# A change to a kernel

A Trainium2 kernel in Tile. Each change is traced through the code before it is run; then its result is given, and at the end why.

## The inputs

From the reference program:

~~~python
D_MODEL = 2048
BATCH = 1
SEQ = 256
DEPTH = 1
CHUNK = 64
PLE_DIM = 256
D_CONV = D_MODEL
CONV_WIDTH = 3
RET_HEADS = 8
RET_DK = D_MODEL // RET_HEADS
RET_DV = 2 * RET_DK
RET_QK = RET_HEADS * RET_DK
RET_V = RET_HEADS * RET_DV
D_FF = -(-8 * D_MODEL // (3 * 256)) * 256
ROPE_BASE = 10000.0
EPS = 1e-6
SPLITS = (D_CONV, D_CONV, D_CONV, RET_QK, RET_QK, RET_V, RET_V, D_MODEL, D_MODEL)
N_IN = sum(SPLITS)
kernel_name = "hybrid_shortconv_retention_block"
_first_inputs = setup_inputs
_narrow_inputs = setup_inputs
_drawn_inputs = setup_inputs
def setup_inputs(seed: int = 0) -> dict:
    key = jax.random.key(seed)
    ks = jax.random.split(key, 18)
    f32 = jnp.float32
    def w(k, shape, fan_in):
        return jax.random.normal(k, shape, f32) * (fan_in ** -0.5)
    def gain(k, shape):
        return 1.0 + 0.01 * jax.random.normal(k, shape, f32)
    return {
        "x": jax.random.normal(ks[0], (BATCH, SEQ, D_MODEL), f32),
        "p": jax.random.normal(ks[1], (DEPTH, BATCH, SEQ, PLE_DIM), f32),
        "g_mix": gain(ks[2], (DEPTH, D_MODEL)),
        "w_in": w(ks[3], (DEPTH, D_MODEL, N_IN), D_MODEL),
        "conv_w": w(ks[4], (DEPTH, CONV_WIDTH, D_CONV), CONV_WIDTH),
        "w_conv_out": w(ks[5], (DEPTH, D_CONV, D_MODEL), D_CONV),
        "g_ret": gain(ks[6], (DEPTH, RET_V)),
        "w_ret_out": w(ks[7], (DEPTH, RET_V, D_MODEL), RET_V),
        "w_o": w(ks[8], (DEPTH, D_MODEL, D_MODEL), D_MODEL),
        "g_ffn": gain(ks[9], (DEPTH, D_MODEL)),
        "w_ffn_in": w(ks[10], (DEPTH, D_MODEL, 2 * D_FF), D_MODEL),
        "w_ffn_out": w(ks[11], (DEPTH, D_FF, D_MODEL), D_FF),
        "g_ple": gain(ks[12], (DEPTH, D_MODEL)),
        "w_ple_gate": w(ks[13], (DEPTH, D_MODEL, D_MODEL), D_MODEL),
        "w_ple_proj": w(ks[14], (DEPTH, PLE_DIM, D_MODEL), PLE_DIM),
        "g_final": gain(ks[15], (D_MODEL,)),
    }
def setup_inputs(seed=0):
    import zlib
    import numpy as np
    out = dict(_first_inputs(seed))
    spreads = {}
    factors = {}
    for name, (base, spread) in spreads.items():
        noise = np.random.default_rng([zlib.crc32(name.encode()), seed]).standard_normal(out[name].shape)
        drawn = base * np.exp(spread * noise) if base else spread * noise
        out[name] = __import__('jax').numpy.asarray(drawn.astype(out[name].dtype))
    for name, factor in factors.items():
        out[name] = (out[name] * factor).astype(out[name].dtype)
    return out
def setup_inputs(seed=0):
    out = dict(_narrow_inputs(seed))
    wider = {'g_mix': 6.05, 'g_ret': 12.0, 'g_ffn': 10.32, 'g_ple': 12.0, 'g_final': 6.19}
    for name, times in wider.items():
        mean = out[name].mean()
        out[name] = (mean + times * (out[name] - mean)).astype(out[name].dtype)
    return out
def setup_inputs(seed=0):
    import zlib
    import numpy as np
    out = dict(_drawn_inputs(seed))
    spreads = {}
    factors = {'g_ple': 3.283}
    for name, (base, spread) in spreads.items():
        noise = np.random.default_rng([zlib.crc32(name.encode()), seed]).standard_normal(out[name].shape)
        drawn = base * np.exp(spread * noise) if base else spread * noise
        out[name] = __import__('jax').numpy.asarray(drawn.astype(out[name].dtype))
    for name, factor in factors.items():
        out[name] = (out[name] * factor).astype(out[name].dtype)
    return out
~~~

## The kernel

This version passes the check below. Parts that the changes do not touch are left out, as marked.

~~~python
from contextlib import ExitStack
from functools import partial
import numpy as np
import concourse.bass as bass
import concourse.tile as tile
from concourse import mybir
from concourse._compat import with_exitstack
from concourse.masks import make_identity
F32 = mybir.dt.float32
F32R = mybir.dt.float32r
AF = mybir.ActivationFunctionType
ALU = mybir.AluOpType
P = 128
D = 2048
S = 256
NT = S // P
PLE = 256
HEADS = 8
DK = 256
DV = 512
CHUNK = 64
D_FF = 5632
EPS = 1e-6
# ... lines 24 to 29 stand in the diff
C_RG = C_RV + HEADS * DV
C_GC = C_RG + HEADS * DV
C_GR = C_GC + D
G_MIX, G_FFN, G_PLE, G_CONV, G_RET = 0, 16, 32, 48, 96
def shape_constants():
    f32 = np.float32
    half = DK // 2
    inv = np.power(f32(ROPE_BASE), -np.arange(half, dtype=f32) / f32(half)).astype(f32)
    ang = np.arange(S, dtype=f32)[:, None] * inv[None, :]
    rope = np.stack([np.cos(ang), np.sin(ang)], axis=1).astype(f32)
    gamma = 1.0 - 2.0 ** (-5.0 - np.arange(HEADS))
    n, m = np.arange(S)[None, :], np.arange(S)[:, None]
# ... lines 42 to 46 left out
def block_kernel(
    ctx: ExitStack,
    tc: tile.TileContext,
    x: bass.AP,
    p: bass.AP,
    g_mix: bass.AP,
    w_in: bass.AP,
    conv_w: bass.AP,
    w_conv_out: bass.AP,
    g_ret: bass.AP,
    w_ret_out: bass.AP,
    w_o: bass.AP,
    g_ffn: bass.AP,
    w_ffn_in: bass.AP,
    w_ffn_out: bass.AP,
    g_ple: bass.AP,
    w_ple_gate: bass.AP,
    w_ple_proj: bass.AP,
    g_final: bass.AP,
    rope: bass.AP,
    masks: bass.AP,
    out: bass.AP,
):
# ... lines 70 to 87 stand in the diff
    def group_done():
        for item in waiting:
            item[0] -= 1
        while waiting and min(item[0] for item in waiting) <= 0:
            i = next(i for i, item in enumerate(waiting) if item[0] <= 0)
            waiting.pop(i)[1]()
    gains = const.tile([P, P], F32, name="gains")
    gains_in = small.tile([P, P], F32, name="gains_in", bufs=1)
    mix_in = small.tile([G_FFN, P], F32, name="mix_in", bufs=1)
# ... lines 97 to 101 left out
    warm = small.tile([P, NT], F32, name="warm", bufs=1)
    nc.scalar.activation(out=warm, in_=minus_half, func=AF.Sigmoid)
    warm_ps = aux("warm_ps")
    for i in range(16):
        nc.tensor.transpose(out=warm_ps[:, 0, :P], in_=ident, identity=ident)
    def transposed(src, j0, name):
        pt = aux(name)
        for t in range(NT):
            for j in range(2):
                nc.tensor.transpose(
                    out=pt[:, j, t * P : (t + 1) * P],
                    in_=src[:, t, (j0 + j) * P : (j0 + j + 1) * P],
# ... lines 114 to 120 stand in the diff
        for j0 in range(0, nk, 2):
            pt = transposed(src, j0, f"{name}_t{j0}")
            if gain is None:
                nc.scalar.copy(out=hi[:, j0 : j0 + 2, :], in_=pt)
                nc.vector.tensor_tensor(
                    out=lo[:, j0 : j0 + 2, :], in0=pt, in1=hi[:, j0 : j0 + 2, :].bitcast(F32), op=ALU.subtract
                )
            else:
                for j in range(2):
                    g = gains[:, gain + j0 + j : gain + j0 + j + 1]
                    nc.scalar.activation(out=hi[:, j0 + j, :], in_=pt[:, j, :], func=AF.Copy, scale=g)
                    nc.vector.scalar_tensor_tensor(
                        out=lo[:, j0 + j, :],
                        in0=pt[:, j, :],
                        scalar=g,
                        in1=hi[:, j0 + j, :].bitcast(F32),
# ... lines 137 to 143 stand in the diff
            at, jn = 0, min(step, kn - j)
            for w, c0, cn in pieces:
                nc.sync.dma_start(
                    out=raw[:, j : j + jn, at : at + cn],
                    in_=w[(k0 + j) * P : (k0 + j + jn) * P, c0 : c0 + cn].rearrange("(c p) n -> p c n", p=P),
# ... lines 149 to 160 stand in the diff
        return parts
    def products(ps, left, right, t, first, last):
        (xh, xl), (wh, wl) = left, right
        ts = slice(t * P, (t + 1) * P)
        nc.tensor.matmul(out=ps, lhsT=xh[:, ts], rhs=wh, start=first, stop=False)
# ... lines 166 to 172 stand in the diff
            kn = min(KG, nk - k0)
            raw = load(pieces, k0, kn, name) if loaded is None else loaded[k0 // KG]
            parts = split(raw, kn, name)
            for j in range(kn):
                for t in range(NT):
                    products(ps[t], lhs[k0 + j], parts[j], t, k0 + j == 0, k0 + j == nk - 1)
            group_done()
        return ps
    def rsqrt(r, var, scale, name, bias=EPS):
        n = r.shape[1]
        v, h, y, e = (
            small.tile([P, NT], F32, tag=f"{name}_{x}", name=f"{name}_{x}")[:, :n] for x in ("v", "h", "y", "e")
        )
        nc.vector.tensor_scalar(out=v, in0=var, scalar1=scale, scalar2=bias, op0=ALU.mult, op1=ALU.add)
        nc.gpsimd.tensor_tensor(out=y, in0=v, in1=minus_half[:, :n], op=ALU.pow)
        nc.vector.tensor_scalar(out=h, in0=v, scalar1=-0.5, scalar2=None, op0=ALU.mult)
        if n == 1:
            nc.vector.scalar_tensor_tensor(out=e, in0=y, scalar=h, in1=y, op0=ALU.mult, op1=ALU.mult)
# ... lines 191 to 194 left out
    class RowScale:
        def __init__(self, name, chunks=D // W):
            self.name = name
            self.parts = const.tile([P, NT, chunks], F32, name=f"{name}_parts")
            self.r = const.tile([P, NT], F32, name=f"{name}_r")
        def add(self, src, n, tiles=range(NT)):
            for t in tiles:
                junk = small.tile([P, W], F32, tag="junk", name="junk", bufs=1)
                nc.scalar.activation(
                    out=junk[:, : src.shape[2]],
                    in_=src[:, t, :],
                    func=AF.Square,
                    accum_out=self.parts[:, t, n : n + 1],
                )
        def done(self):
            s = small.tile([P, NT], F32, tag="ssum", name="ssum")
            nc.vector.reduce_sum(s, self.parts, axis=mybir.AxisListType.X)
            rsqrt(self.r, s, 1.0 / D, "rms")
            return [self.r[:, t : t + 1] for t in range(NT)]
        def so_far(self, t, n):
            s = small.tile([P, 1], F32, tag="part", name="part")
            nc.vector.reduce_sum(s, self.parts[:, t, :n], axis=mybir.AxisListType.X)
            nc.vector.tensor_scalar(out=s, in0=s, scalar1=1.0 / D, scalar2=EPS, op0=ALU.mult, op1=ALU.add)
            return s
# ... lines 219 to 225 stand in the diff
        t = blk([P, NT, W], F32, f"x_in{n}")
        step = W // 2 if n == 0 else W
# ... lines 228 to 241 stand in the diff
    r1 = rows1.done()
    for row, src in (
        (G_FFN, g_ffn),
        (G_PLE, g_ple),
        (G_CONV, conv_w.rearrange("a t d -> a (t d)")),
        (G_RET, g_ret),
    ):
        n = src.shape[1] // P
        nc.sync.dma_start(out=gains_in[row : row + n, :], in_=src[0].rearrange("(c p) -> c p", p=P))
    nc.vector.memset(gains_in[:G_FFN, :], 0.0)
    rope_sb = const.tile([P, NT, 2, DK // 2], F32, name="rope_sb")
    nc.sync.dma_start(out=rope_sb, in_=rope.rearrange("(t p) a f -> p t a f", p=P))
    def ready_gains():
        gains_ps = aux("gains_ps")
# ... lines 256 to 329 stand in the diff
        for i, m in enumerate((1, 0)):
            ms = slice(m * P, (m + 1) * P)
            for d in range(2):
                (qh, ql), (kh, kl) = qkT[d], qkT[2 + d]
                for n, (kk, qq) in enumerate(((kh, qh), (kh, ql), (kl, qh))):
                    nc.tensor.matmul(
                        out=sc[:, i, :], lhsT=kk[:, ms], rhs=qq, start=d == n == 0, stop=d == 1 and n == 2
                    )
        pr = small.tile([P, 3 * P], F32, tag="pr", name=f"pr{h}", bufs=1)
        ph = small.tile([P, 3 * P], F32R, tag="ph", name=f"ph{h}", bufs=1)
        pl = small.tile([P, 3 * P], F32R, tag="pl", name=f"pl{h}", bufs=1)
        nc.vector.tensor_tensor(
            out=pr, in0=sc.rearrange("p a n -> p (a n)")[:, P:], in1=mask, op=ALU.mult
        )
        nc.scalar.copy(out=ph, in_=pr)
        nc.vector.tensor_tensor(out=pl, in0=pr, in1=ph.bitcast(F32), op=ALU.subtract)
        return ph, pl
    def mix_values(h, ph, pl, vh, vl, on):
# ... lines 348 to 354 stand in the diff
                    nc.tensor.matmul(
                        out=o,
                        lhsT=pp[:, bs],
                        rhs=vv[:, m, :],
                        start=i == n == 0,
                        stop=i == len(blocks) - 1 and n == 2,
                    )
            bn = small.tile([P, 6], F32, tag="bn", name="bn")
            nc.vector.bn_stats(out=bn, in_=o)
            nc.vector.bn_aggr(out=stats[:, t, :], in_=bn)
            o_ps.append(o)
        rstd = small.tile([P, NT], F32, tag="rstd", name=f"rstd{h}")
        rsqrt(rstd, stats[:, :, 1], 1.0, "gn")
        for t in range(NT):
            nc.vector.tensor_scalar(
                out=on[:, t, :],
                in0=o_ps[t],
                scalar1=stats[:, t, 0:1],
                scalar2=rstd[:, t : t + 1],
                op0=ALU.subtract,
                op1=ALU.mult,
# ... lines 376 to 389 stand in the diff
            ab = blk([P, 2, 4, P], F32, f"ab{h}_{t}")
            for which in range(2):
                nc.vector.scalar_tensor_tensor(
                    out=ab[:, which],
                    in0=ps[t].rearrange("p (g f) -> p g f", f=P),
                    scalar=r1[t],
                    in1=rope_sb[:, t, which, :].unsqueeze(1).broadcast_to([P, 4, P]),
                    op0=ALU.mult,
                    op1=ALU.mult,
# ... lines 399 to 402 left out
            nc.vector.tensor_tensor(
                out=o4[:, :, 0, :], in0=a4[:, :, 0, :], in1=b4[:, :, 1, :], op=ALU.subtract
            )
            nc.vector.tensor_tensor(out=o4[:, :, 1, :], in0=a4[:, :, 1, :], in1=b4[:, :, 0, :], op=ALU.add)
        qkT = []
        later(2, partial(turn_qk, h, qk, qkT))
        ps = project(hT, D // P, [(w_in[0], C_RV + h * DV, DV)], f"v{h}")
        vh = blk([P, NT, W], F32R, f"vh{h}")
        vl = blk([P, NT, W], F32R, f"vl{h}")
        for t in range(NT):
            nc.scalar.activation(out=vh[:, t, :], in_=ps[t], func=AF.Copy, scale=r1[t])
            nc.vector.scalar_tensor_tensor(
                out=vl[:, t, :],
                in0=ps[t],
                scalar=r1[t],
                in1=vh[:, t, :].bitcast(F32),
# ... lines 419 to 493 stand in the diff
        nc.scalar.activation(out=y[:, t, :], in_=pg, func=AF.Sigmoid, scale=r3[t])
        nc.vector.tensor_tensor(out=y[:, t, :], in0=pp, in1=y[:, t, :], op=ALU.mult)
        nc.vector.tensor_tensor(out=y[:, t, :], in0=y[:, t, :], in1=part[:, t, :], op=ALU.add)
        rows4.add(y, n, [t])
    last = D // W - 1
    for n in range(last):
        pg = project(h3T, D // P, [(w_ple_gate[0], n * W, W)], f"pg{n}")
        if n == 0:
            r3 = rows3.done()
        gf = blk([P, W], F32, f"gf{n}")
        nc.sync.dma_start(out=gf, in_=g_final[n * W : (n + 1) * W].partition_broadcast(P))
        pp = project(pT, PLE // P, [(w_ple_proj[0], n * W, W)], f"pp{n}")
        y = blk([P, NT, W], F32, f"x3_{n}")
        x3.append(y)
        for t in range(NT):
            embed(t, n, pg[t], pp[t], y, x2[n])
            nc.vector.tensor_tensor(out=y[:, t, :], in0=y[:, t, :], in1=gf, op=ALU.mult)
    gf = blk([P, W], F32, f"gf{last}")
    nc.sync.dma_start(out=gf, in_=g_final[last * W :].partition_broadcast(P))
    pp = project(pT, PLE // P, [(w_ple_proj[0], last * W, W)], f"pp{last}")
    parts = []
    for k0 in range(0, D // P, KG):
        raw = load([(w_ple_gate[0], last * W, W)], k0, KG, f"pg{last}_{k0}")
        parts += split(raw, KG, f"pg{last}_{k0}", pool=blk_pool)
    y = blk([P, NT, W], F32, f"x3_{last}")
# ... lines 519 to 525 stand in the diff
            embed(t, last + i, pg, pp[t][:, half], y[:, :, half], x2[last][:, :, half])
            if i == 0:
                s = rows4.so_far(t, last + 1)
        r4 = rows4.done_with(t, last + 1, s)
        ends = [(z, None) for z in x3] + [(y, gf)]
        for n, (z, g) in enumerate(ends):
            z = z[:, t, :]
            if g is not None:
                nc.vector.scalar_tensor_tensor(out=z, in0=z, scalar=r4, in1=g, op0=ALU.mult, op1=ALU.mult)
            elif n == 0:
                nc.vector.tensor_scalar(out=z, in0=z, scalar1=r4, scalar2=None, op0=ALU.mult)
            else:
                nc.scalar.activation(out=z, in_=z, func=AF.Copy, scale=r4)
            nc.sync.dma_start(out=out_v[:, t, n * W : (n + 1) * W], in_=z)
_INS = [
    "x", "p", "g_mix", "w_in", "conv_w", "w_conv_out", "g_ret", "w_ret_out", "w_o",
    "g_ffn", "w_ffn_in", "w_ffn_out", "g_ple", "w_ple_gate", "w_ple_proj", "g_final",
]
def kernel(**inputs):
# ... lines 545 to 550 left out
    for name, value in given:
        a = np.ascontiguousarray(value)
        arrays[f"in_{name}_dram"] = a
        args.append(
            nc.dram_tensor(f"in_{name}_dram", a.shape, mybir.dt.from_np(a.dtype), kind="ExternalInput").ap()
        )
    args.append(nc.dram_tensor("out_0_dram", (1, S, D), F32, kind="ExternalOutput").ap())
# ... lines 558 to 561 left out
~~~

## The check

Each version is built for the chip and then run in the instruction-level simulator with its race detector on. The run must end, and the outputs must be finite and agree with the reference within bounds. A version can fail by a data race, a semaphore race, a deadlock, NaN or inf, wrong values, a read of memory that it has not written, or a refusal by the build. The simulator fills memory that was never written with NaN and refuses most reads of bytes that still belong to an earlier tile. Tile gives a tile its slot at its first write; tiles of one tag take their slots in the order in which the code first writes them, while other ready work may be reordered; a deadlock over slots is found when the kernel is built.

## Change 1, to the kernel above

~~~diff
--- before.py
+++ after.py
@@ -24,6 +24,9 @@
 ROPE_BASE = 10000.0
 W = 512
 KG = 4
+NBLK = 28
+FAST3 = (False, True, False, True, False, True, False, False)
+FAST4 = (False, True, False, True, True, False, True, False)
 C_B, C_C, C_V = 0, D, 2 * D
 C_Q, C_K = 3 * D, 4 * D
 C_RV = 5 * D
@@ -70,18 +73,20 @@
     nc = tc.nc
     PSUM = bass.MemoryType.PSUM
     const = ctx.enter_context(tc.tile_pool(name="const", bufs=1))
-    blk_pool = ctx.enter_context(tc.tile_pool(name="blk", bufs=36))
+    small = ctx.enter_context(tc.tile_pool(name="small", bufs=2))
+    blk_pool = ctx.enter_context(tc.tile_pool(name="blk", bufs=NBLK))
+    diff_pool = ctx.enter_context(tc.tile_pool(name="diff", bufs=4))
     raw_pool = ctx.enter_context(tc.tile_pool(name="raw", bufs=4))
-    split_pool = ctx.enter_context(tc.tile_pool(name="split", bufs=3))
-    small = ctx.enter_context(tc.tile_pool(name="small", bufs=2))
-    ps_mm = ctx.enter_context(tc.tile_pool(name="ps_mm", bufs=4, space=PSUM))
-    ps_aux = ctx.enter_context(tc.tile_pool(name="ps_aux", bufs=4, space=PSUM))
+    part_pool = ctx.enter_context(tc.tile_pool(name="part", bufs=6))
+    ps_pool = ctx.enter_context(tc.tile_pool(name="ps", bufs=8, space=PSUM))
     x_v = x[0].rearrange("(t p) n -> p t n", p=P)
     out_v = out[0].rearrange("(t p) n -> p t n", p=P)
     def blk(shape, dtype, name):
         return blk_pool.tile(shape, dtype, tag="blk", name=name)
     def aux(name):
-        return ps_aux.tile([P, 2, S], F32, tag="aux", name=name)
+        return ps_pool.tile([P, 2, S], F32, tag="ps", name=name)
+    def bank(name):
+        return ps_pool.tile([P, W], F32, tag="ps", name=name)
     waiting = []
     def later(groups, fn):
         waiting.append([groups, fn])
@@ -114,7 +119,7 @@
                     identity=ident,
                 )
         return pt
-    def transposed_split(src, name, gain=None, wide=W):
+    def transposed_split(src, name, gain=None, wide=W, forms=None, tiles=None):
         nk = wide // P
         hi = blk([P, nk, S], F32R, f"{name}_hi")
         lo = blk([P, nk, S], F32R, f"{name}_lo")
@@ -137,7 +142,108 @@
                         op0=ALU.mult,
                         op1=ALU.subtract,
                     )
-        return [(hi[:, j, :], lo[:, j, :]) for j in range(nk)]
+        turned = [(hi[:, j, :], lo[:, j, :]) for j in range(nk)]
+        if tiles is not None:
+            tiles.append((hi, lo))
+        if forms is not None:
+            further_forms(hi, lo, *forms, name)
+        return turned
+    t1, t2 = slice(0, P), slice(P, 2 * P)
+    def further_forms(hi, lo, forms, fast, name):
+        stt = nc.vector.scalar_tensor_tensor
+        tt = nc.vector.tensor_tensor
+        for j0 in range(0, hi.shape[1], 2):
+            i = len(forms)
+            if not any(fast[i:]):
+                forms.append(None)
+                continue
+            js = slice(j0, j0 + 2)
+            a = small.tile([P, 2, S], F32, tag="form_a", name=f"{name}_a", bufs=1)
+            tt(out=a, in0=hi[:, js, :].bitcast(F32), in1=lo[:, js, :].bitcast(F32), op=ALU.add)
+            n = 4 if fast[i] else 2
+            mix = small.tile([P, 4, P], F32, tag="form_m", name=f"{name}_m", bufs=1)[:, :n, :]
+            if fast[i]:
+                a11, a12, a21, a22 = a[:, 0, t1], a[:, 1, t1], a[:, 0, t2], a[:, 1, t2]
+                stt(out=mix[:, 0, :], in0=a21, scalar=-1.0, in1=a22, op0=ALU.mult, op1=ALU.subtract)
+                stt(out=mix[:, 1, :], in0=mix[:, 0, :], scalar=-1.0, in1=a11, op0=ALU.mult, op1=ALU.subtract)
+                tt(out=mix[:, 2, :], in0=a11, in1=a21, op=ALU.subtract)
+                tt(out=mix[:, 3, :], in0=a12, in1=mix[:, 1, :], op=ALU.subtract)
+                more = blk([P, 2, 4, P], F32R, f"{name}_s")
+            else:
+                tt(out=mix, in0=a[:, :, t1], in1=a[:, :, t2], op=ALU.subtract)
+                more = diff_pool.tile([P, 2, 2, P], F32R, tag="diff", name=f"{name}_d")
+            nc.scalar.copy(out=more[:, 0], in_=mix)
+            tt(out=more[:, 1], in0=mix, in1=more[:, 0].bitcast(F32), op=ALU.subtract)
+            forms.append([(more[:, 0, k, :], more[:, 1, k, :]) for k in range(n)])
+    def thrice(ps, stat, mov, first, last):
+        (xh, xl), (wh, wl) = stat, mov
+        nc.tensor.matmul(out=ps, lhsT=xh, rhs=wh, start=first, stop=False)
+        nc.tensor.matmul(out=ps, lhsT=xh, rhs=wl, start=False, stop=False)
+        nc.tensor.matmul(out=ps, lhsT=xl, rhs=wh, start=False, stop=last)
+    def product_group(lhs, forms, fast, w, c1, c2, name):
+        last_fast = max(i for i, f in enumerate(fast) if f)
+        left = {p: 0 for p in range(1, 9)}
+        for i, f in enumerate(fast):
+            for p in (1, 2, 3, 4, 5, 6, 7) if f else (2, 4, 3, 5) if i < last_fast else (2, 4, 3, 8):
+                left[p] += 1 if f else 2
+        total, banks = dict(left), {}
+        def add(p, stat, mov):
+            if p not in banks:
+                banks[p] = bank(f"{name}_p{p}")
+            thrice(banks[p], stat, mov, left[p] == total[p], left[p] == 1)
+            left[p] -= 1
+        tt = nc.vector.tensor_tensor
+        ca = blk([P, NT, W], F32, f"{name}_ca")
+        cb = blk([P, NT, W], F32, f"{name}_cb")
+        for i, f in enumerate(fast):
+            rows = w[2 * i * P : 2 * (i + 1) * P, :].rearrange("(c p) n -> p c n", p=P)
+            raw = raw_pool.tile([P, 4, W], F32, tag="raw", name=f"{name}_raw{i}")
+            nc.sync.dma_start(out=raw[:, 1:3, :], in_=rows[:, :, c1 : c1 + W])
+            nc.sync.dma_start(out=raw[:, 0:4:3, :], in_=rows[:, :, c2 : c2 + W])
+            blocks = lhs[2 * i : 2 * i + 2]
+            (a11, a21), (a12, a22) = ([(h[:, t], l[:, t]) for t in (t1, t2)] for h, l in blocks)
+            if f:
+                b11, b21, b22 = halves(raw[:, 1:4, :], f"{name}_b{i}")
+                tt(out=raw[:, 1, :], in0=raw[:, 1, :], in1=raw[:, 0, :], op=ALU.subtract)
+                tt(out=raw[:, 0, :], in0=raw[:, 3, :], in1=raw[:, 0, :], op=ALU.subtract)
+                tt(out=raw[:, 3, :], in0=raw[:, 3, :], in1=raw[:, 1, :], op=ALU.add)
+                tt(out=raw[:, 2, :], in0=raw[:, 2, :], in1=raw[:, 3, :], op=ALU.subtract)
+                t3, tt1, t4, tt2 = halves(raw, f"{name}_t{i}")
+                s1, s2, s3, s4 = forms[i]
+                for p, stat, mov in (
+                    (1, a11, b11),
+                    (2, a12, b21),
+                    (3, s4, b22),
+                    (7, s3, t3),
+                    (6, s2, tt2),
+                    (5, s1, tt1),
+                    (4, a22, t4),
+                ):
+                    add(p, stat, mov)
+            else:
+                b12, b11, b21, b22 = halves(raw, f"{name}_b{i}")
+                for j, (x1, x2, b1, b2) in enumerate(((a11, a21, b11, b12), (a12, a22, b21, b22))):
+                    add(2, x1, b1)
+                    add(4, x2, b1)
+                    if i < last_fast:
+                        add(5, x2, b2)
+                        add(3, forms[i][j], b2)
+                    else:
+                        add(3, x1, b2)
+                        add(8, x2, b2)
+            if i == last_fast:
+                nc.scalar.copy(out=ca[:, 0, :], in_=banks[1])
+                tt(out=cb[:, 0, :], in0=banks[6], in1=ca[:, 0, :], op=ALU.add)
+                tt(out=ca[:, 1, :], in0=banks[7], in1=cb[:, 0, :], op=ALU.add)
+                tt(out=cb[:, 1, :], in0=banks[5], in1=ca[:, 1, :], op=ALU.add)
+                tt(out=cb[:, 0, :], in0=banks[5], in1=cb[:, 0, :], op=ALU.add)
+            if i < len(fast) - 1:
+                group_done()
+        for p, c, t in ((2, ca, 0), (4, ca, 1), (3, cb, 0), (8, cb, 1)):
+            if p in banks:
+                tt(out=c[:, t, :], in0=banks[p], in1=c[:, t, :], op=ALU.add)
+        group_done()
+        return ca, cb
     def load(pieces, k0, kn, name, step=KG):
         raw = raw_pool.tile([P, KG, W], F32, tag="raw", name=f"{name}_raw")
         for j in range(0, kn, step):
@@ -149,12 +255,25 @@
                 )
                 at += cn
         return raw
+    def load_pair(w, k, c1, c2, name):
+        raw = raw_pool.tile([P, 4, W], F32, tag="raw", name=f"{name}_raw")
+        rows = w[k * P : (k + 2) * P, :].rearrange("(c p) n -> p c n", p=P)
+        nc.sync.dma_start(out=raw[:, 0:2, :], in_=rows[:, :, c1 : c1 + W])
+        nc.sync.dma_start(out=raw[:, 2:4, :], in_=rows[:, :, c2 : c2 + W])
+        return raw
     last_copy = [None]
-    def split(raw, kn, name, pool=split_pool):
+    def halves(src, name):
+        n = src.shape[1]
+        hi, lo = (part_pool.tile([P, 4, W], F32R, tag="part", name=f"{name}_{x}") for x in ("hi", "lo"))
+        last_copy[0] = nc.scalar.copy(out=hi[:, :n, :], in_=src)
+        nc.vector.tensor_tensor(out=lo[:, :n, :], in0=src, in1=hi[:, :n, :].bitcast(F32), op=ALU.subtract)
+        return [(hi[:, j, :], lo[:, j, :]) for j in range(n)]
+    def split(raw, kn, name, pool=None):
+        if pool is None:
+            return halves(raw[:, :kn, :], name)
         parts = []
         for h0 in range(0, kn, 2):
-            tags = ("hi", "lo") if pool is split_pool else ("blk", "blk")
-            hi, lo = (pool.tile([P, 2, W], F32R, tag=g, name=f"{name}_{x}{h0}") for g, x in zip(tags, ("hi", "lo")))
+            hi, lo = (pool.tile([P, 2, W], F32R, tag="blk", name=f"{name}_{x}{h0}") for x in ("hi", "lo"))
             last_copy[0] = nc.scalar.copy(out=hi, in_=raw[:, h0 : h0 + 2, :])
             nc.vector.tensor_tensor(out=lo, in0=raw[:, h0 : h0 + 2, :], in1=hi.bitcast(F32), op=ALU.subtract)
             parts += [(hi[:, j, :], lo[:, j, :]) for j in range(2)]
@@ -166,7 +285,7 @@
         nc.tensor.matmul(out=ps, lhsT=xh[:, ts], rhs=wl, start=False, stop=False)
         nc.tensor.matmul(out=ps, lhsT=xl[:, ts], rhs=wh, start=False, stop=last)
     def project(lhs, nk, pieces, name, loaded=None, before=None):
-        ps = [ps_mm.tile([P, W], F32, tag="mm", name=f"{name}_ps{t}") for t in range(NT)]
+        ps = [bank(f"{name}_ps{t}") for t in range(NT)]
         for k0 in range(0, nk, KG):
             if before is not None:
                 before(k0)
@@ -219,7 +338,7 @@
         def done_with(self, t, n, s):
             rsqrt(self.r[:, t : t + 1], self.parts[:, t, n : n + 1], 1.0 / D, "rms", bias=s)
             return self.r[:, t : t + 1]
-    hT = []
+    hT, hT_tiles = [], []
     rows1 = RowScale("r1")
     x_in, loaded = [], []
     for n in range(D // W):
@@ -228,14 +347,14 @@
         for c in range(n * W, (n + 1) * W, step):
             nc.sync.dma_start(out=t[:, :, c - n * W : c - n * W + step], in_=x_v[:, :, c : c + step])
         x_in.append(t)
-        loaded.append(load([(w_in[0], C_C, W)], n * KG, KG, "cc0", step=2))
+        loaded.append(load([(w_in[0], C_RG, W)], n * KG, KG, "g0", step=2))
     mix_ps = aux("mix_ps")
     nc.tensor.transpose(out=mix_ps[:, 0, :G_FFN], in_=mix_in, identity=ident[:G_FFN, :G_FFN])
     nc.vector.tensor_copy(gains[:, :G_FFN], mix_ps[:, 0, :G_FFN])
     def ready_x(k0):
         n = k0 // KG
-        hT.extend(transposed_split(x_in[n], f"hT{n}", G_MIX + 4 * n))
-    first = project(hT, D // P, [], "cc0", loaded=loaded, before=ready_x)
+        hT.extend(transposed_split(x_in[n], f"hT{n}", G_MIX + 4 * n, tiles=hT_tiles))
+    first = project(hT, D // P, [], "g0", loaded=loaded, before=ready_x)
     with tc.issue_after(last_copy[0].ins):
         for n in range(D // W):
             rows1.add(x_in[n], n)
@@ -256,74 +375,6 @@
         nc.tensor.transpose(out=gains_ps[:, 0, :P], in_=gains_in, identity=ident)
         nc.vector.tensor_copy(gains[:, G_FFN:], gains_ps[:, 0, G_FFN:P])
     later(3, ready_gains)
-    ycT = []
-    def conv_u(n, u, uT, y):
-        nc.vector.memset(uT[:, :, 0:2], 0.0)
-        for j0 in (0, 2):
-            pt = transposed(u, j0, f"uT{n}_{j0}")
-            nc.scalar.copy(out=uT[:, j0 : j0 + 2, 2:], in_=pt)
-        for j in range(4):
-            c = G_CONV + 4 * n + j
-            nc.vector.tensor_scalar(
-                out=y[:, j, :], in0=uT[:, j, 0:S], scalar1=gains[:, c : c + 1], scalar2=None, op0=ALU.mult
-            )
-            for tap in (1, 2):
-                c += 16
-                nc.vector.scalar_tensor_tensor(
-                    out=y[:, j, :],
-                    in0=uT[:, j, tap : tap + S],
-                    scalar=gains[:, c : c + 1],
-                    in1=y[:, j, :],
-                    op0=ALU.mult,
-                    op1=ALU.add,
-                )
-    def conv_gate(n, cb, y):
-        yh = blk([P, 4, S], F32R, f"ych{n}")
-        yl = blk([P, 4, S], F32R, f"ycl{n}")
-        for j0 in (0, 2):
-            js = slice(j0, j0 + 2)
-            pt = transposed(cb, j0, f"bT{n}_{j0}")
-            nc.vector.tensor_tensor(out=y[:, js, :], in0=pt, in1=y[:, js, :], op=ALU.mult)
-            nc.scalar.copy(out=yh[:, js, :], in_=y[:, js, :])
-            nc.vector.tensor_tensor(
-                out=yl[:, js, :], in0=y[:, js, :], in1=yh[:, js, :].bitcast(F32), op=ALU.subtract
-            )
-        ycT.extend((yh[:, j, :], yl[:, j, :]) for j in range(4))
-    for n in range(D // W):
-        ps = first if n == 0 else project(hT, D // P, [(w_in[0], C_C + n * W, W)], f"cc{n}")
-        cc = blk([P, NT, W], F32, f"cc{n}")
-        for t in range(NT):
-            nc.scalar.activation(out=cc[:, t, :], in_=ps[t], func=AF.Copy, scale=r1[t])
-        ps = project(hT, D // P, [(w_in[0], C_V + n * W, W)], f"cv{n}")
-        u = blk([P, NT, W], F32, f"u{n}")
-        for t in range(NT):
-            nc.vector.scalar_tensor_tensor(
-                out=u[:, t, :], in0=ps[t], scalar=r1[t], in1=cc[:, t, :], op0=ALU.mult, op1=ALU.mult
-            )
-        uT = small.tile([P, 4, S + 2], F32, tag="uT", name=f"uT{n}", bufs=1)
-        y = blk([P, 4, S], F32, f"y{n}")
-        later(1, partial(conv_u, n, u, uT, y))
-        ps = project(hT, D // P, [(w_in[0], C_B + n * W, W)], f"cb{n}")
-        cb = blk([P, NT, W], F32, f"cb{n}")
-        for t in range(NT):
-            nc.scalar.activation(out=cb[:, t, :], in_=ps[t], func=AF.Copy, scale=r1[t])
-        later(1, partial(conv_gate, n, cb, y))
-    conv_part, gate_ret = [], []
-    for n in range(D // W):
-        ps = project(hT, D // P, [(w_in[0], C_GC + n * W, W)], f"gc{n}")
-        gc = blk([P, NT, W], F32, f"gc{n}")
-        for t in range(NT):
-            nc.scalar.activation(out=gc[:, t, :], in_=ps[t], func=AF.Sigmoid, scale=r1[t])
-        ps = project(hT, D // P, [(w_in[0], C_GR + n * W, W)], f"gr{n}")
-        gr = blk([P, NT, W], F32, f"gr{n}")
-        for t in range(NT):
-            nc.scalar.activation(out=gr[:, t, :], in_=ps[t], func=AF.Sigmoid, scale=r1[t])
-        gate_ret.append(gr)
-        ps = project(ycT, D // P, [(w_conv_out[0], n * W, W)], f"co{n}")
-        co = blk([P, NT, W], F32, f"co{n}")
-        for t in range(NT):
-            nc.vector.tensor_tensor(out=co[:, t, :], in0=ps[t], in1=gc[:, t, :], op=ALU.mult)
-        conv_part.append(co)
     yrT = []
     def scores(h, qkT, mask):
         sc = aux(f"sc{h}")
@@ -348,7 +399,7 @@
         o_ps = []
         stats = small.tile([P, NT, 2], F32, tag="stats", name=f"stats{h}")
         for t, blocks in enumerate((((1, 0),), ((2, 0), (0, 1)))):
-            o = ps_aux.tile([P, W], F32, tag="aux", name=f"o{h}_{t}")
+            o = bank(f"o{h}_{t}")
             for i, (b, m) in enumerate(blocks):
                 bs = slice(b * P, (b + 1) * P)
                 for n, (pp, vv) in enumerate(((ph, vh), (ph, vl), (pl, vh))):
@@ -376,14 +427,27 @@
             )
     def turn_qk(h, qk, qkT):
         qkT.extend(transposed_split(qk, f"qkT{h}"))
-    def attend(h, qkT, mask, vh, vl, on):
+    def attend(h, qkT, mask, vh, vl, sg):
         ph, pl = scores(h, qkT, mask)
-        later(1, partial(mix_values, h, ph, pl, vh, vl, on))
+        on = blk([P, NT, W], F32, f"on{h}")
+        later(1, partial(mix_and_gate, h, ph, pl, vh, vl, on, sg))
+    def mix_and_gate(h, ph, pl, vh, vl, on, sg):
+        mix_values(h, ph, pl, vh, vl, on)
+        nc.vector.tensor_tensor(out=on, in0=on, in1=sg, op=ALU.mult)
+        later(1, partial(turn_y, h, on))
     def turn_y(h, on):
         yrT.extend(transposed_split(on, f"yrT{h}", G_RET + 4 * h))
-    for h in range(HEADS):
+    def head(h, ps=None):
         mask = small.tile([P, 3 * P], F32, tag="mask", name=f"mask{h}")
         nc.sync.dma_start(out=mask, in_=masks[h])
+        if ps is None:
+            ps = project(hT, D // P, [(w_in[0], C_RG + h * DV, DV)], f"g{h}")
+        sg = blk([P, NT, W], F32, f"sg{h}")
+        for t in range(NT):
+            nc.scalar.activation(out=sg[:, t, :], in_=ps[t], func=AF.Sigmoid, scale=r1[t])
+            nc.vector.scalar_tensor_tensor(
+                out=sg[:, t, :], in0=ps[t], scalar=r1[t], in1=sg[:, t, :], op0=ALU.mult, op1=ALU.mult
+            )
         ps = project(hT, D // P, [(w_in[0], C_Q + h * DK, DK), (w_in[0], C_K + h * DK, DK)], f"qk{h}")
         qk = blk([P, NT, W], F32, f"qk{h}")
         for t in range(NT):
@@ -419,75 +483,177 @@
                 op0=ALU.mult,
                 op1=ALU.subtract,
             )
-        on = blk([P, NT, W], F32, f"on{h}")
-        later(1, partial(attend, h, qkT, mask, vh, vl, on))
-        ps = project(hT, D // P, [(w_in[0], C_RG + h * DV, DV)], f"g{h}")
-        sg = blk([P, NT, W], F32, f"sg{h}")
-        for t in range(NT):
-            nc.scalar.activation(out=sg[:, t, :], in_=ps[t], func=AF.Sigmoid, scale=r1[t])
+        later(1, partial(attend, h, qkT, mask, vh, vl, sg))
+    acc = []
+    def ret_out(half):
+        for n in range(0, D // W, 2):
+            cs = (n, n + 1)
+            ps = {(c, t): bank(f"ro{half}_{c}_ps{t}") for c in cs for t in range(NT)}
+            for i in range(D // P // 2):
+                k = half * D // P + 2 * i
+                raw = load_pair(w_ret_out[0], k, n * W, (n + 1) * W, f"ro{half}_{n}")
+                ws = halves(raw, f"ro{half}_{n}_{i}")
+                for j in range(2):
+                    for c in cs:
+                        for t in range(NT):
+                            ts = slice(t * P, (t + 1) * P)
+                            xh, xl = yrT[k + j]
+                            thrice(
+                                ps[c, t], (xh[:, ts], xl[:, ts]), ws[2 * (c - n) + j], i == j == 0, i == 7 and j == 1
+                            )
+                group_done()
+            for c in cs:
+                if half == 0:
+                    acc.append(blk([P, NT, W], F32, f"acc{c}"))
+                for t in range(NT):
+                    if half == 0:
+                        nc.scalar.copy(out=acc[c][:, t, :], in_=ps[c, t])
+                    else:
+                        nc.vector.tensor_tensor(out=acc[c][:, t, :], in0=ps[c, t], in1=acc[c][:, t, :], op=ALU.add)
+    head(0, first)
+    for h in range(1, HEADS // 2):
+        head(h)
+    head(4)
+    ret_out(0)
+    for h in range(5, HEADS):
+        head(h)
+    ycT, ycF = [], []
+    def conv_u(n, u, uT, y):
+        nc.vector.memset(uT[:, :, 0:2], 0.0)
+        for j0 in (0, 2):
+            pt = transposed(u, j0, f"uT{n}_{j0}")
+            nc.scalar.copy(out=uT[:, j0 : j0 + 2, 2:], in_=pt)
+        for j in range(4):
+            c = G_CONV + 4 * n + j
+            nc.scalar.activation(out=y[:, j, :], in_=uT[:, j, 0:S], func=AF.Copy, scale=gains[:, c : c + 1])
+            for tap in (1, 2):
+                c += 16
+                nc.vector.scalar_tensor_tensor(
+                    out=y[:, j, :],
+                    in0=uT[:, j, tap : tap + S],
+                    scalar=gains[:, c : c + 1],
+                    in1=y[:, j, :],
+                    op0=ALU.mult,
+                    op1=ALU.add,
+                )
+    def conv_gate(n, cb, y):
+        yh = blk([P, 4, S], F32R, f"ych{n}")
+        yl = blk([P, 4, S], F32R, f"ycl{n}")
+        for j0 in (0, 2):
+            js = slice(j0, j0 + 2)
+            pt = transposed(cb, j0, f"bT{n}_{j0}")
+            nc.vector.tensor_tensor(out=y[:, js, :], in0=pt, in1=y[:, js, :], op=ALU.mult)
+            nc.scalar.copy(out=yh[:, js, :], in_=y[:, js, :])
+            nc.vector.tensor_tensor(
+                out=yl[:, js, :], in0=y[:, js, :], in1=yh[:, js, :].bitcast(F32), op=ALU.subtract
+            )
+        ycT.extend((yh[:, j, :], yl[:, j, :]) for j in range(4))
+        further_forms(yh, yl, ycF, FAST3, f"ycF{n}")
+    hF = []
+    for n in range(D // W):
+        further_forms(*hT_tiles[n], hF, FAST3, f"hF{n}")
+    ys = {}
+    def conv_cv(n):
+        c, v = product_group(hT, hF, FAST3, w_in[0], C_C + n * W, C_V + n * W, f"cv{n}")
+        for t in range(NT):
+            nc.scalar.activation(out=c[:, t, :], in_=c[:, t, :], func=AF.Copy, scale=r1[t])
             nc.vector.scalar_tensor_tensor(
-                out=sg[:, t, :], in0=ps[t], scalar=r1[t], in1=sg[:, t, :], op0=ALU.mult, op1=ALU.mult
+                out=v[:, t, :], in0=v[:, t, :], scalar=r1[t], in1=c[:, t, :], op0=ALU.mult, op1=ALU.mult
             )
-            nc.vector.tensor_tensor(out=on[:, t, :], in0=on[:, t, :], in1=sg[:, t, :], op=ALU.mult)
-        later(1, partial(turn_y, h, on))
-    mT = []
+        uT = small.tile([P, 4, S + 2], F32, tag="uT", name=f"uT{n}", bufs=1)
+        ys[n] = blk([P, 4, S], F32, f"y{n}")
+        later(2, partial(conv_u, n, v, uT, ys[n]))
+    def conv_b(n):
+        bs = product_group(hT, hF, FAST3, w_in[0], C_B + n * W, C_B + (n + 1) * W, f"cb{n}")
+        for i, b in enumerate(bs):
+            for t in range(NT):
+                nc.scalar.activation(out=b[:, t, :], in_=b[:, t, :], func=AF.Copy, scale=r1[t])
+            later(2 + i, partial(conv_gate, n + i, b, ys[n + i]))
+    conv_cv(0)
+    ret_out(1)
+    conv_cv(1)
+    conv_b(0)
+    conv_cv(2)
+    conv_cv(3)
+    conv_b(2)
+    gates, mT = [], []
     def turn_m(n, m):
-        mT.extend(transposed_split(m, f"mT{n}"))
+        mT.extend(transposed_split(m, f"mT{n}", forms=(mF, FAST3)))
     for n in range(D // W):
-        ps = project(yrT, HEADS * DV // P, [(w_ret_out[0], n * W, W)], f"ro{n}")
-        m = blk([P, NT, W], F32, f"m{n}")
-        for t in range(NT):
-            nc.vector.tensor_tensor(out=m[:, t, :], in0=ps[t], in1=gate_ret[n][:, t, :], op=ALU.mult)
-            nc.vector.tensor_tensor(out=m[:, t, :], in0=m[:, t, :], in1=conv_part[n][:, t, :], op=ALU.add)
-        later(1, partial(turn_m, n, m))
-    x1, h2T = [], []
+        gc, gr = product_group(hT, hF, FAST3, w_in[0], C_GC + n * W, C_GR + n * W, f"gate{n}")
+        for g in (gc, gr):
+            for t in range(NT):
+                nc.scalar.activation(out=g[:, t, :], in_=g[:, t, :], func=AF.Sigmoid, scale=r1[t])
+        nc.vector.tensor_tensor(out=gr, in0=gr, in1=acc[n], op=ALU.mult)
+        gates.append((gc, gr))
+    mF = []
+    for n in range(0, D // W, 2):
+        ms = product_group(ycT, ycF, FAST3, w_conv_out[0], n * W, (n + 1) * W, f"co{n}")
+        for i, m in enumerate(ms):
+            gc, gr = gates[n + i]
+            nc.vector.tensor_tensor(out=m, in0=m, in1=gc, op=ALU.mult)
+            nc.vector.tensor_tensor(out=m, in0=m, in1=gr, op=ALU.add)
+            later(2 + i, partial(turn_m, n + i, m))
+    x1, h2T, h2F = [], [], []
     rows2 = RowScale("r2")
-    def turn_x(n, xn, rows, gain, turned, name):
-        turned.extend(transposed_split(xn, f"{name}{n}", gain + 4 * n))
+    def turn_x(n, xn, rows, gain, turned, name, forms=None):
+        turned.extend(transposed_split(xn, f"{name}{n}", gain + 4 * n, forms=forms))
         rows.add(xn, n)
-    for n in range(D // W):
-        res = blk([P, NT, W], F32, f"res{n}")
-        nc.sync.dma_start(out=res, in_=x_v[:, :, n * W : (n + 1) * W])
-        ps = project(mT, D // P, [(w_o[0], n * W, W)], f"wo{n}")
-        xn = blk([P, NT, W], F32, f"x1_{n}")
-        for t in range(NT):
-            nc.vector.tensor_tensor(out=xn[:, t, :], in0=ps[t], in1=res[:, t, :], op=ALU.add)
-        x1.append(xn)
-        later(1, partial(turn_x, n, xn, rows2, G_FFN, h2T, "h2T"))
-    aT = []
+    for n in range(0, D // W, 2):
+        xs = product_group(mT, mF, FAST3, w_o[0], n * W, (n + 1) * W, f"wo{n}")
+        for i, xn in enumerate(xs):
+            res = blk([P, NT, W], F32, f"res{n + i}")
+            nc.sync.dma_start(out=res, in_=x_v[:, :, (n + i) * W : (n + i + 1) * W])
+            nc.vector.tensor_tensor(out=xn, in0=xn, in1=res, op=ALU.add)
+            x1.append(xn)
+            later(2 + i, partial(turn_x, n + i, xn, rows2, G_FFN, h2T, "h2T", (h2F, FAST4)))
+    aT = {}
+    x2, h3T, pT = x1, [], []
+    rows3 = RowScale("r3")
+    NF = D_FF // W
+    scale2 = [None]
     def turn_a(n, a):
-        aT.extend(transposed_split(a, f"aT{n}"))
-    for n in range(D_FF // W):
-        ps = project(h2T, D // P, [(w_ffn_in[0], n * W, W)], f"fa{n}")
-        if n == 0:
-            r2 = rows2.done()
+        aT[n] = transposed_split(a, f"aT{n}")
+    def ffn_in(n):
+        a, b = product_group(h2T, h2F, FAST4, w_ffn_in[0], n * W, D_FF + n * W, f"f{n}")
+        r2 = scale2[0] = scale2[0] or rows2.done()
         sa = blk([P, NT, W], F32, f"sa{n}")
         for t in range(NT):
-            nc.scalar.activation(out=sa[:, t, :], in_=ps[t], func=AF.Sigmoid, scale=r2[t])
+            nc.scalar.activation(out=sa[:, t, :], in_=a[:, t, :], func=AF.Sigmoid, scale=r2[t])
             nc.vector.scalar_tensor_tensor(
-                out=sa[:, t, :], in0=ps[t], scalar=r2[t], in1=sa[:, t, :], op0=ALU.mult, op1=ALU.mult
+                out=a[:, t, :], in0=a[:, t, :], scalar=r2[t], in1=sa[:, t, :], op0=ALU.mult, op1=ALU.mult
             )
-        ps = project(h2T, D // P, [(w_ffn_in[0], D_FF + n * W, W)], f"fb{n}")
-        for t in range(NT):
             nc.vector.scalar_tensor_tensor(
-                out=sa[:, t, :], in0=ps[t], scalar=r2[t], in1=sa[:, t, :], op0=ALU.mult, op1=ALU.mult
+                out=a[:, t, :], in0=b[:, t, :], scalar=r2[t], in1=a[:, t, :], op0=ALU.mult, op1=ALU.mult
             )
-        later(1, partial(turn_a, n, sa))
-    x2, h3T, pT = [], [], []
-    rows3 = RowScale("r3")
+        later(2, partial(turn_a, n, a))
+    def ffn_out(chunks, c, last=False):
+        ps = [bank(f"fo{chunks[0]}_{c}_ps{t}") for t in range(NT)]
+        for n in chunks:
+            raw = load([(w_ffn_out[0], c * W, W)], n * KG, KG, f"fo{n}_{c}")
+            ws = split(raw, KG, f"fo{n}_{c}")
+            for j in range(KG):
+                for t in range(NT):
+                    ends = n == chunks[0] and j == 0, n == chunks[-1] and j == KG - 1
+                    products(ps[t], aT[n][j], ws[j], t, *ends)
+            group_done()
+        for t in range(NT):
+            nc.vector.tensor_tensor(out=x1[c][:, t, :], in0=ps[t], in1=x1[c][:, t, :], op=ALU.add)
+        if last:
+            later(1, partial(turn_x, c, x2[c], rows3, G_PLE, h3T, "h3T"))
     def turn_p(p_in):
         pT.extend(transposed_split(p_in, "pT", wide=PLE))
-    for n in range(D // W):
-        if n == 1:
-            p_in = blk([P, NT, PLE], F32, "p_in")
-            nc.sync.dma_start(out=p_in, in_=p[0, 0].rearrange("(t p) n -> p t n", p=P))
-            later(4, partial(turn_p, p_in))
-        ps = project(aT, D_FF // P, [(w_ffn_out[0], n * W, W)], f"fo{n}")
-        xn = blk([P, NT, W], F32, f"x2_{n}")
-        for t in range(NT):
-            nc.vector.tensor_tensor(out=xn[:, t, :], in0=ps[t], in1=x1[n][:, t, :], op=ALU.add)
-        x2.append(xn)
-        later(1, partial(turn_x, n, xn, rows3, G_PLE, h3T, "h3T"))
+    for n in range(NF):
+        ffn_in(n)
+        if n >= 2:
+            part = (n // 2 - 1) * 2
+            for c in (0, 1) if n % 2 == 0 and n < NF - 1 else (2, 3) if n % 2 else ():
+                ffn_out((part, part + 1), c)
+    p_in = blk([P, NT, PLE], F32, "p_in")
+    nc.sync.dma_start(out=p_in, in_=p[0, 0].rearrange("(t p) n -> p t n", p=P))
+    later(4, partial(turn_p, p_in))
+    for c in range(D // W):
+        ffn_out((NF - 3, NF - 2, NF - 1), c, last=True)
     x3 = []
     rows4 = RowScale("r4", D // W + 1)
     def embed(t, n, pg, pp, y, part):
@@ -519,7 +685,7 @@
     halves = [slice(0, W // 2), slice(W // 2, W)]
     for t in range(NT):
         for i, half in enumerate(halves):
-            pg = ps_mm.tile([P, W], F32, tag="mm", name=f"pg{last}_{t}{i}")[:, half]
+            pg = bank(f"pg{last}_{t}{i}")[:, half]
             for k in range(D // P):
                 wh, wl = parts[k]
                 products(pg, h3T[k], (wh[:, half], wl[:, half]), t, k == 0, k == D // P - 1)
~~~

### Trace

1. Hunks in order.
- Constants: `NBLK = 28`, `FAST3`, `FAST4`.
- Pools: `blk` 36→28 slots; new `diff` (4) and `part` (6); `split` removed; `ps_mm` and `ps_aux` merged into one tag `ps`, 8 banks; helper `bank`.
- `transposed_split` gains `forms`, `tiles`.
- New `further_forms`, `thrice`, `product_group` (seven-product scheme, banks 1 to 8, tiles `ca`, `cb`, in-place edits of `raw`).
- New `load_pair`, new function `halves` (tag `part`); `split` with `pool=None` calls `halves`.
- `project` takes `bank`; the first projection becomes `C_RG`.
- Conv and gate blocks move behind the heads; `on` is allocated in `attend`; `ret_out(half)` with `acc`.
- FFN interleaved, `x2` aliases `x1`, `aT` a dict.
- Last hunk: `pg` takes `bank`; the line `halves = [slice(0, W // 2), slice(W // 2, W)]` stays.

2. Name `halves`. Does the list shadow the function? Both live in the scope of `block_kernel`. The list is bound after `split(raw, KG, ..., pool=blk_pool)`, which takes the `blk` branch. Later code calls the helpers `bank`, `products`, `embed` and `rows4` only. Every `halves(...)` call precedes the rebinding.

3. Algebra. `raw` = [B12, B11, B21, B22]. s1 = −A21−A22, s2 = A21+A22−A11, s3 = A11−A21, s4 = A12−s2. Edits: raw1 = B11−B12 = −T1; raw0 = B22−B12 = T3; raw3 = B22+B11−B12 = T2; raw2 = B21−T2 = −T4. Unpacking `t3, tt1, t4, tt2` matches slots 0 to 3. Bank 5 = (−S1)(−T1) = P5, bank 4 = −A22·T4. `ca0 = P1`, `cb0 = P1+P6`, `ca1 = cb0+P7`, `cb1 = ca1+P5`, `cb0 += P5`; finally `ca0 += P2`, `ca1 += bank 4`, `cb0 += P3`. These are the Winograd sums. Slow pairs before `last_fast`: bank 5 gets A2·b2 (reaches cb0 and cb1), bank 3 gets (A1−A2)·b2, so cb0 totals A1·b2. After it, bank 8 feeds cb1. Values agree with the plain product.

4. Flags. FAST3, `last_fast` = 5: totals bank1 3, bank2 13, bank3 13, bank4 13, bank5 9, bank6 3, bank7 3, bank8 4, equal to the `add` calls. Each group owns a whole bank, so `start` clears no other group's bits. Seven banks are live until i = 5; banks 1, 5, 6, 7 are then read out before bank 8.

5. PSUM slots. Seven banks plus one `aux` fit in 8. At a group's start the previous group's banks are released by `tt` adds that need only earlier matmuls and the earlier writes of `ca` and `cb`. `ret_out` holds 4 banks beside `sc` and two `o` banks: 7. No cycle here.

6. Deferred indices. `ret_out(0)` needs `yrT[12..15]` at i = 6. Head 3's `attend` fires at the first group of head 4, `turn_y` two groups later at most; present. `ret_out(1)` follows eight `group_done` calls of `cv0`; `yrT[28..31]` present. `wo0` needs `mT[8]` at i = 4: `turn_m(2)` fires after i = 1, `turn_m(3)` after i = 2. `mF` is bound before `turn_m` first runs, inside `co2`. `rows2.done()` follows all four `turn_x`. `ffn_out((0,1), 0)` at n = 2: `turn_a(1)` fired in group 2. The final `aT[10]` fires after two groups, needed at the third chunk. Indices close.

7. `diff` slots (4). With FAST3, diff tiles exist for i = 0, 2, 4: three per set. `hF` holds three until `gate3`, its last reader. `conv_gate(0)` is queued by `later(2, ...)` in `conv_b(0)` and fires inside `cv2`: `further_forms(yh, yl, ycF, ...)` takes i = 0, the fourth slot. `conv_gate(1)` fires one group later and handles i = 2: `more = diff_pool.tile(...)`, a fifth tile. Does a slot come free? ycF's first tile is read only in `co0`, hF's only finish in `gate3`. So the write `nc.scalar.copy(out=more[:, 0], in_=mix)` for ycF i = 2 must wait for the release of hF's i = 0 tile, after `gate3` i = 0 matmuls.

8. Is that wait a cycle? Tile may reorder other ready work, so same-tag order decides. `mix` (tag `form_m`, `bufs=1`) of ycF i = 2 is held until that copy. The next trip, ycF i = 3, writes `a` (tag `form_a`), then needs `form_m`, and only then writes `more = blk(...)` named `ycF1_s`. That `blk` tile is written in code order before every later `blk` tile. Later `blk` tiles include `cv2_ca` (first written at i = 5 of `cv2`, after the firing at i = 2), and `ca`, `cb` of `cv3`, `cb2`, `gate0` to `gate2`.

9. Closing the chain. `gate3` i = 0 needs `raw`, `part` and `ps` slots, all first written in code order behind those of `cv2` and `cv3`. Banks 1, 5, 6, 7 of `cv2` release only through `nc.scalar.copy(out=ca[:, 0, :], in_=banks[1])` and the `tt` lines into `ca`, `cb`; banks 2, 3, 4 through adds into them. `cv2_ca` waits on `ycF1_s` (tag order), which waits on `form_m`, which waits on the fifth `diff` tile, which waits on `gate3`'s `add(3, forms[i][j], b2)`, which needs a `ps` slot after `cv2`'s seven or eight are freed. The cycle is complete on every schedule.

10. Check of the count. `ycF` length when `conv_gate(1)` runs is 2 (two entries from `conv_gate(0)`, `hi.shape[1]` = 4). `any(FAST3[2:])` is true, `FAST3[2]` is False, so the `diff` branch is taken. `hF` i = 4 likewise takes it (`FAST3[5]` true). hF's i = 6, 7 append None. The total of five live tiles stands.

11. Space. Per partition: `blk` 28×4 KiB = 112, `raw` 4×8 = 32, `part` 6×8 = 48, `diff` 4×2 = 8: 200 KiB. The earlier version held 144 + 32 + 24 = 200 KiB, so these are equal. `small` grows by `form_a` 2 KiB and `form_m` 2 KiB. Printed small tags: `uT` 4128 B, `pr`/`ph`/`pl` 4608, `mask` 3072, `junk` 2048, `gains_in` and `mix_in` 1024, forms 4096, about 18.5 KiB; const adds `rope_sb` 2 KiB, `gains`, `ident` 1 KiB. That gives roughly 222 KiB, and about 218 KiB for the passing version, above the ≈208 KiB usable figure in the Trainium skill's "SBUF — State Buffer" but under its 224 KiB active size. So the passing version shows the limit is not 208. Some allocations are left out; the total cannot be formed in bytes, and a refusal for space remains possible.

12. `blk` pressure near `cv2`: hT 8, hF 3, acc 4, ys, b, yh/yl, ca/cb, roughly 24 to 28; a second slot cycle is possible there, of the same class. Operands: each `tt` has at most one PSUM input; the DMA view `raw[:, 0:4:3, :]` steps within the partition row.

13. Weighing. The arithmetic and indices hold. The certain fault is the slot cycle over tag `diff` (five live tiles, four slots), tied through `form_m`, `blk` and `ps` order; it should be found when the kernel is built. A refusal for SBUF space could come earlier but is not shown by the printed lines. The forecast is a deadlock.

Verdict before the run: it deadlocks (chance of passing: 6 in 100).

### Result

The version deadlocked.

~~~text
DeadlockException: Deadlock detected!
Tile uT1_5776 (needed by I-5854, InstMemset from kernel.py::522) is waiting for a slot of tag 'uT' of pool 'small' (bufs=1); all of that tag's slots are held by uT0_4951.
Tile o7_1_4697 (needed by I-4698, InstMatmult from kernel.py::406) is waiting for a slot of tag 'ps' of pool 'ps' (bufs=8); all of that tag's slots are held by cv0_p1_4665, cv0_p2_4602, cv0_p3_4614, cv0_p4_4606, cv0_p5_4610, cv0_p6_4679, cv0_p7_4675, o7_0_4690.
Tile ro1_0_1_hi_4991 (needed by I-4993, InstTensorCopy from kernel.py::268) is waiting for a slot of tag 'part' of pool 'part' (bufs=6); all of that tag's slots are held by cv0_b6_hi_4883, cv0_b6_lo_4884, cv0_b7_hi_4915, cv0_b7_lo_4916, ro1_0_0_hi_4960, ro1_0_0_lo_4961.
Tile ro1_0_raw_5137 (needed by I-5138, InstDMACopy from kernel.py::261) is waiting for a slot of tag 'raw' of pool 'raw' (bufs=4); all of that tag's slots are held by ro1_0_raw_4988, ro1_0_raw_5044, ro1_0_raw_5075, ro1_0_raw_5106.
If the tiles on a line above must be live at the same time, raise bufs= for their tag or give some of them another tag.
  line 724, in kernel: with tile.TileContext(nc, schedule_with_timeline_sim=True) as tc:
~~~

## Trying a fix

The `ps` line is the root: `o7_1` finds eight banks held by `cv0_p1` to `cv0_p7` and `o7_0`. `attend` of head 7 fires after group 0 of `conv_cv(0)`, `mix_and_gate` after group 1, when seven banks are open; `mix_values` needs two, so nine. The added order `conv_cv(0)`, `ret_out(1)` set it off. With `ret_out(1)` first, four plus two suffice; `yrT[28]` comes after group 2, before group 6. The `uT`, `part` and `raw` lines follow. Two more overruns: `further_forms` in `conv_gate` keeps five `diff` tiles on four slots and reaches 29 `blk` tiles in `gate1`; building `ycF` after the gates cures both. The closing `split` needs 13+16+1 = 30 `blk` tiles; `part` slots, idle there, can take its first quarter.

~~~diff
--- before.py
+++ after.py
@@ -518,5 +518,5 @@
     for h in range(5, HEADS):
         head(h)
-    ycT, ycF = [], []
+    ycT, ycF, yc_tiles = [], [], []
     def conv_u(n, u, uT, y):
         nc.vector.memset(uT[:, :, 0:2], 0.0)
@@ -549,5 +549,5 @@
             )
         ycT.extend((yh[:, j, :], yl[:, j, :]) for j in range(4))
-        further_forms(yh, yl, ycF, FAST3, f"ycF{n}")
+        yc_tiles.append((yh, yl))
     hF = []
     for n in range(D // W):
@@ -570,6 +570,6 @@
                 nc.scalar.activation(out=b[:, t, :], in_=b[:, t, :], func=AF.Copy, scale=r1[t])
             later(2 + i, partial(conv_gate, n + i, b, ys[n + i]))
+    ret_out(1)
     conv_cv(0)
-    ret_out(1)
     conv_cv(1)
     conv_b(0)
@@ -588,4 +588,6 @@
         gates.append((gc, gr))
     mF = []
+    for n in range(D // W):
+        further_forms(*yc_tiles[n], ycF, FAST3, f"ycF{n}")
     for n in range(0, D // W, 2):
         ms = product_group(ycT, ycF, FAST3, w_conv_out[0], n * W, (n + 1) * W, f"co{n}")
@@ -681,5 +683,5 @@
     for k0 in range(0, D // P, KG):
         raw = load([(w_ple_gate[0], last * W, W)], k0, KG, f"pg{last}_{k0}")
-        parts += split(raw, KG, f"pg{last}_{k0}", pool=blk_pool)
+        parts += split(raw, KG, f"pg{last}_{k0}", pool=None if k0 == 0 else blk_pool)
     y = blk([P, NT, W], F32, f"x3_{last}")
     halves = [slice(0, W // 2), slice(W // 2, W)]
~~~

In code order no tag should now exceed its slots: `ps` reaches 8 with one `aux` beside seven banks, `diff` 3 of 4, `part` 4 of 6, and `blk` 27 in `gate2` and 26 at the closing split. `ycF` is built once `gate3` has read the `hF` tiles, so its copies wait only on earlier work. The sums are unchanged. The chief remaining risk is rounding against the bounds. Chance of passing: 77 in 100.

The patched version passed the check.

The run confirms that the patched version passes in the simulator; it was not run on a chip. Moving `ret_out(1)` cures the reported fault for the check. The `ycF`, `blk` and closing `split` hunks were not tested alone. "keeps five `diff` tiles" is too low: `conv_gate(2)` adds a sixth. Given up are `conv_cv(0)` ahead of `ret_out(1)` and `ycF` built between the products. Calling `group_done()` twice before `conv_cv(0)` would run head 7's `attend` and `mix_and_gate` before its banks open and keep that order; this was not run.

## Why change 1 failed

The rule is that tiles whose uses need one another must fit in their tag together. Here the first `o` tile waits for `rsqrt`, which needs both. The open banks likely cannot leave first: `ca` and `cb` follow `on` in tag `blk`. Before the change the `o` tiles had `ps_aux`, four banks apart from `ps_mm`. The Trainium skill's "PSUM — Partial Sum Buffer" gives 8 banks in all.

On a chip. The build stops while the instructions are being ordered, so no program exists and nothing reaches a chip.

The trace in hindsight. The deadlock was forecast from the wrong cause: steps 7 to 10 built a later cycle over `diff`, which the message does not name and no run tested alone.

Step 5 is false in "No cycle here": it left out the deferred calls of head 7 that fire inside `cv0`. Step 7 is false in "read only in `co0`": `co2` reads `ycF` too. Step 13 is false in calling the `diff` cycle "The certain fault": the build stopped earlier, in `cv0`.

Step 11 left a refusal for space open; none came, and the patched version keeps every pool's `bufs`. Step 12 looked for `blk` pressure at `cv2`, where a recount in code order gives 23; it rises above 28 in `gate1` (29), in `gate2` (30) and at the closing `split` (30), which the trace did not count.

To carry over. When PSUM pools are merged into one tag and work is deferred with `later`, place each deferred call at the group where it fires and add the banks it needs at once to the banks the surrounding group holds. Check above all the last trip's deferred work that spills into the next phase. When a pool shrinks, recount its tag through to the last line.
